# A change to a kernel

A Trainium2 kernel in Tile for eight cores. Each change is traced through the code before it is run; then its result is given, and at the end why.

## The inputs

From the reference program:

~~~python
D_MODEL = 1024
BATCH = 1
SEQ = 2048
DEPTH = 1
CHUNK = 64
NORM_EPS = 1e-6
ATT_HEADS = 8
ATT_HEAD_DIM = 64
ATT_WIDTH = ATT_HEADS * ATT_HEAD_DIM
LEFT_CHUNKS = 8
BAND_CHUNKS = LEFT_CHUNKS + 1
MAX_REL_DIST = 256
N_REL = 2 * MAX_REL_DIST + 1
MLSTM_HEADS = 4
MLSTM_HEAD_DIM = 128
MLSTM_WIDTH = MLSTM_HEADS * MLSTM_HEAD_DIM
CONV_WIDTH = 4
D_FF = 4 * D_MODEL
IN_SIZES = (ATT_WIDTH, ATT_WIDTH, ATT_WIDTH,
            MLSTM_WIDTH, MLSTM_WIDTH, MLSTM_WIDTH, MLSTM_WIDTH,
            MLSTM_HEADS, MLSTM_HEADS,
            D_MODEL, D_MODEL)
D_IN = 3 * ATT_WIDTH + 4 * MLSTM_WIDTH + 2 * MLSTM_HEADS + 2 * D_MODEL
kernel_name = "hybrid_gated_chunkattn_mlstm_block"
_drawn_inputs = setup_float32
def setup_float32(seed: int = 0) -> dict:
    key = jax.random.key(0)
    ks = jax.random.split(key, 16)
    f32 = jnp.float32
    nrm = lambda k, shape, scale: jax.random.normal(k, shape, f32) * scale
    return {
        "x": nrm(ks[0], (BATCH, SEQ, D_MODEL), 1.0),
        "mix_norm_g": 1.0 + nrm(ks[1], (DEPTH, D_MODEL), 0.02),
        "w_in": nrm(ks[2], (DEPTH, D_MODEL, D_IN), D_MODEL ** -0.5),
        "conv_w": nrm(ks[3], (DEPTH, CONV_WIDTH, 2 * MLSTM_WIDTH), CONV_WIDTH ** -0.5),
        "conv_b": nrm(ks[4], (DEPTH, 2 * MLSTM_WIDTH), 0.01),
        "b_igate": nrm(ks[5], (DEPTH, MLSTM_HEADS), 0.1),
        "b_fgate": 3.0 + 3.0 * jax.random.uniform(ks[6], (DEPTH, MLSTM_HEADS), f32),
        "rel_bias": nrm(ks[7], (DEPTH, ATT_HEADS, N_REL), 0.2),
        "mh_norm_g": 1.0 + nrm(ks[8], (DEPTH, MLSTM_WIDTH), 0.02),
        "w_att_proj": nrm(ks[9], (DEPTH, ATT_WIDTH, D_MODEL), ATT_WIDTH ** -0.5),
        "w_mlstm_proj": nrm(ks[10], (DEPTH, MLSTM_WIDTH, D_MODEL), MLSTM_WIDTH ** -0.5),
        "w_out": nrm(ks[11], (DEPTH, D_MODEL, D_MODEL), D_MODEL ** -0.5),
        "ffn_norm_g": 1.0 + nrm(ks[12], (DEPTH, D_MODEL), 0.02),
        "w_up": nrm(ks[13], (DEPTH, D_MODEL, D_FF), D_MODEL ** -0.5),
        "w_down": nrm(ks[14], (DEPTH, D_FF, D_MODEL), D_FF ** -0.5),
        "final_norm_g": 1.0 + nrm(ks[15], (D_MODEL,), 0.02),
    }
def setup_float32(seed=0):
    import zlib
    import numpy as np
    out = dict(_drawn_inputs(seed))
    spreads = {}
    factors = {'mix_norm_g': 4.739,
     'conv_b': 64.0,
     'b_igate': 200.0,
     'rel_bias': 6.763,
     'mh_norm_g': 78.421,
     'ffn_norm_g': 11.096,
     'final_norm_g': 22.894}
    for name, (base, spread) in spreads.items():
        noise = np.random.default_rng([zlib.crc32(name.encode()), seed]).standard_normal(out[name].shape)
        drawn = base * np.exp(spread * noise) if base else spread * noise
        out[name] = __import__('jax').numpy.asarray(drawn.astype(out[name].dtype))
    for name, factor in factors.items():
        out[name] = (out[name] * factor).astype(out[name].dtype)
    return out
def setup_inputs():
    return {k: jnp.asarray(v).astype(jnp.bfloat16) for k, v in setup_float32(0).items()}
~~~

## The kernel

This version passes the check below. Parts that the changes do not touch are left out, as marked.

~~~python
import math
import numpy as np
import concourse.bass as bass
from concourse import mybir
from concourse.libnrt import CoreAddress
from concourse.replica_groups import get_dma_mask_from_physical, logical_to_physical_core_id
F32 = mybir.dt.float32
BF16 = mybir.dt.bfloat16
ACT = mybir.ActivationFunctionType
ALU = mybir.AluOpType
AX = mybir.AxisListType
ENG = mybir.EngineType
GROUPS = [list(range(8))]
# ... lines 14 to 20 stand in the diff
    dst = logical_to_physical_core_id(l - l % 8 + rank, arm.node_id_4)
    a = CoreAddress.from_physical(dst)
    mask = get_dma_mask_from_physical(src, dst)
    return dict(pid=a.pnc, routing_id=a.rid, dma_engine_mask=mask), bin(mask).count("1")
def arrivals(arm, rank):
    l = arm.logical
    dst = logical_to_physical_core_id(l, arm.node_id_4)
    src = logical_to_physical_core_id(l - l % 8 + rank, arm.node_id_4)
    return bin(get_dma_mask_from_physical(src, dst)).count("1")
def kernel(tc, ins, outs):
    nc = tc.nc
    pools = []
    def open_pool(cm):
        p = cm.__enter__()
        pools.append(cm)
        return p
    def close_pool():
        pools.pop().__exit__(None, None, None)
# ... lines 39 to 46 stand in the diff
    dram = open_pool(tc.tile_pool(name="dram", bufs=1, space=bass.MemoryType.DRAM))
    mid = open_pool(tc.sbuf_pool(name="mid", bufs=1))
    work = open_pool(tc.sbuf_pool(name="work", bufs=2))
    rt = np.zeros((8, 24), np.float32)
    for r in range(8):
        rt[r, 0:8] = [0.0 if q < r else NEG for q in range(8)]
        rt[r, 8:16] = [1.0 if q < r else 0.0 for q in range(8)]
        rt[r, 16] = 0.0 if r == 0 else 1.0
        rt[r, 17] = NEG if r < 2 else 0.0
        rt[r, 18] = NEG if r < 1 else 0.0
    rtab = nc.inline_tensor(rt, name="rank_mask")
    ct = np.zeros((P, 4, P), np.float32)
    ct[:, 0, :] = np.eye(P)
    ct[:, 1, :] = np.eye(P)[::-1]
# ... lines 61 to 124 stand in the diff
    nc.vector.tensor_copy(out=idb[:], in_=idf)
    lnsc = math.log(1.0 / math.sqrt(128.0))
# ... lines 127 to 133 stand in the diff
    xn = mid.tile([P, 2, 1024], BF16, name="xn", tag="Q")
    xnT = act.tile([P, 8, 260], BF16, name="xnT")
    parT = const.tile([P, 60], F32, name="parT")
    jks = mid.tile([P, 2, 1032], BF16, name="jks", tag="N")
# ... lines 138 to 148 stand in the diff
            nc.tensor.transpose(tp[:, k, :], xn[:, i, k * P:(k + 1) * P], idb[:])
        o = slice(3 + i * P, 3 + (i + 1) * P)
# ... lines 151 to 167 stand in the diff
                             start=(k == 0), stop=(k == 7))
        return ps
    def tokM(wt, i, ps):
        for k in range(8):
# ... lines 172 to 184 stand in the diff
    nc.gpsimd.tensor_copy(out=gbc[:], in_=gbr[:])
    parh = const.tile([P, 40], F32, name="parh")
    nc.gpsimd.tensor_scalar(out=parh[:], in0=parT[:, 8:48], scalar1=0.5, scalar2=None, op0=ALU.mult)
# ... lines 188 to 209 stand in the diff
    av(0)
    for f in range(4):
        ps = featT(wk, f, 256, 3, mm())
        nc.vector.tensor_copy(out=kvs[:, f * 256:(f + 1) * 256], in_=ps[:, 0:256])
    av(1)
    band(0)
    band(1)
    for arm in tc.SwitchCoreId([ENG.Pool]):
        r = arm.logical % 8
        for d in (1, 2):
            rt_, _ = route(arm, (r + d) % 8)
            cc_kv.remote_dma(halo[:, 2 - d, :], kvs[:], remote_sem=cc_kv.sems[d - 1], **rt_)
        for d in (1, 2):
            cc_kv.wait_inc(cc_kv.sems[d - 1], arrivals(arm, (r - d) % 8), acquire=[halo[:, 2 - d, :]])
    kv_cm.__exit__(None, None, None)
    stall = mid.tile([P, 8, 532], BF16, name="stall")
    st_cm = tc.collective(replica_groups=GROUPS, shared_outs=[stall[:]], sems=1, stream="st")
    cc_st = st_cm.__enter__()
# ... lines 228 to 235 stand in the diff
    fr = mid.tile([4, 256], F32, name="fr")
# ... lines 237 to 259 stand in the diff
    conv = []
    def u_conv(wt, f, F):
        ps = featT(wt, f, 259, 0, mm())
        nc.scalar.copy(out=raw[:, F, 0:259], in_=ps[:, 0:259])
        cv = work.tile([P, 256], F32, name="cv", tag="cv", bufs=4)
        def center():
            nc.scalar.activation(out=cv[:], in_=ps[:, 3:259], func=ACT.Identity, scale=cwh[:, 3, F:F + 1], bias=cbh[:, F:F + 1])
        t0 = work.tile([P, 2, 256], F32, name="t0", tag="t0", bufs=3)
        for j in range(2):
            nc.gpsimd.tensor_tensor(out=t0[:, j, :], in0=raw[:, F, j:j + 256], in1=cwh[:, j, F:F + 1].to_broadcast([P, 256]), op=ALU.mult)
        nc.gpsimd.tensor_tensor(out=t0[:, 0, :], in0=t0[:, 0, :], in1=t0[:, 1, :], op=ALU.add)
        def taps():
            nc.vector.scalar_tensor_tensor(out=cv[:], in0=raw[:, F, 2:258], scalar=cwh[:, 2, F:F + 1], in1=cv[:],
                                           op0=ALU.mult, op1=ALU.add)
            nc.vector.tensor_add(out=cv[:], in0=cv[:], in1=t0[:, 0, :])
        def silu():
            th = work.tile([P, 256], F32, name="th", tag="th", bufs=2)
# ... lines 277 to 281 left out
    def half_tok(wt, i, c):
        ps = mm()
        for k in range(8):
            nc.tensor.matmul(ps[:, 0:256], lhsT=xnT[:, k, 3 + i * P:3 + (i + 1) * P], rhs=wt[:, k, c * 256:(c + 1) * 256],
                             start=(k == 0), stop=(k == 7))
        return ps
    def u_mv(i, c):
        ps = half_tok(wmv, i, c)
        nc.scalar.copy(out=v1[:, i, 2 * c:2 * c + 2, 0:128], in_=ps[:, 0:256].rearrange("p (h d) -> p h d", h=2))
    def u_mo(i, c):
        ps = half_tok(wmo, i, c)
        sl = so[:, i, c * 256:(c + 1) * 256]
        nc.scalar.activation(out=sl, in_=ps[:, 0:256], func=ACT.Tanh, scale=0.5)
        later.append(lambda: nc.vector.tensor_scalar(out=sl, in0=sl, scalar1=1.0, scalar2=None, op0=ALU.add))
    gw = {}
    def u_gate(b, f):
        if f % 4 == 0:
# ... lines 299 to 319 stand in the diff
        t = st_[p]
        s_t, mx = t["s"][hh], t["mx"]
        nc.vector.tensor_tensor_reduce(out=s_t[:, 0:640], in0=s_t[:, 0:640], in1=bq[i][:, 2 * f + hh, :], scale=1.0, scalar=-3.0e38,
                                       op0=ALU.add, op1=ALU.max, accum_out=mx[:, 0, hh:hh + 1])
        nc.vector.tensor_scalar(out=mx[:, 1, hh:hh + 1], in0=mx[:, 0, hh:hh + 1], scalar1=-1.0, scalar2=None, op0=ALU.mult)
    def a_exp(p, hh):
        t = st_[p]
        s_t, mx = t["s"][hh], t["mx"]
        pe = work.tile([P, 640], BF16, name="pe", tag="pe", bufs=4)
        nc.scalar.activation(out=pe[:], in_=s_t[:, 0:640], func=ACT.Exp, bias=mx[:, 1, hh:hh + 1], accum_out=mx[:, 2, hh:hh + 1])
        t["pe"][hh] = pe
    def a_tr(p, hh):
        t = st_[p]
        pt = ps1.tile([P, 5, P], BF16, name="pt", tag="pt", bufs=1)
        for n in range(5):
            nc.tensor.transpose(pt[:, n, :], t["pe"][hh][:, n * P:(n + 1) * P], idb[:])
# ... lines 336 to 343 stand in the diff
        t["pT"][hh] = pT
    def a_pv(p):
        i, f = divmod(p, 4)
        t = st_.pop(p)
        mx = t["mx"]
        o_t = mm("o")
        for hh in range(2):
            h = 2 * f + hh
            for n in range(5):
                g = n + i
                b, half = (halo[:, g // 2, :], g % 2) if g < 4 else (kvs[:, :], g - 4)
                vv = b[:, 1024 + half * 512 + h * 64:1024 + half * 512 + (h + 1) * 64]
                nc.tensor.matmul(o_t[:, hh * 64:(hh + 1) * 64], lhsT=t["pT"][hh][:, n, :], rhs=vv, start=(n == 0), stop=(n == 4))
        nc.vector.reciprocal(out=mx[:, 3, :], in_=mx[:, 2, :])
        nc.vector.tensor_tensor(out=on[i][:, f * P:(f + 1) * P].rearrange("p (a d) -> p a d", a=2),
                                in0=o_t[:, 0:P].rearrange("p (a d) -> p a d", a=2),
                                in1=mx[:, 3, :].unsqueeze(2).to_broadcast([P, 2, 64]), op=ALU.mult)
    def att_out(i):
        at = mm("at")
        for f in range(4):
            nc.tensor.matmul(at[:, f * P:(f + 1) * P], lhsT=on[i][:, f * P:(f + 1) * P], rhs=jb[:], start=True, stop=True)
        nc.scalar.copy(out=attT[:, :, i * P:(i + 1) * P], in_=at[:].rearrange("p (f t) -> p f t", f=4))
    def conv_turn():
        todo = conv[:]
        conv.clear()
        for taps, silu in todo:
            taps()
        for taps, silu in todo:
            silu()
# ... lines 373 to 379 stand in the diff
        a_tr(p, 0)
        if n < 8:
# ... lines 382 to 407 stand in the diff
    nbm = mid.tile([P, 4, 2, P], F32, name="nbm")
    col = const.tile([P, 2, 3, 4], F32, name="col")
    acol = const.tile([P, 2, 4], F32, name="acol")
    wcol = const.tile([P, 2, 4], F32, name="wcol")
    def gate_scan():
        nc.vector.scalar_tensor_tensor(out=fr[:], in0=fr[:], scalar=0.0, in1=ab[:], op0=ALU.min, op1=ALU.subtract)
        nc.vector.tensor_tensor_scan(out=R[:, 2, :], data0=onesr[:], data1=fr[:], initial=0.0, op0=ALU.mult, op1=ALU.add)
        nc.vector.tensor_sub(out=R[:, 0, :], in0=gs[0:4, :], in1=R[:, 2, :])
        nc.vector.tensor_tensor_scan(out=R[:, 1, :], data0=onesr[:], data1=R[:, 0, :], initial=-3.0e38, op0=ALU.mult, op1=ALU.max)
        nc.vector.tensor_scalar(out=R[:, 3, :], in0=R[:, 1, :], scalar1=-1.0, scalar2=None, op0=ALU.mult)
        gd = dram.tile([4, 512], F32, name="gd")
        nc.sync.dma_start(out=gd[:], in_=R[:, 2:4, :].rearrange("p a b -> p (a b)"))
        gda = gd[:]
        nc.sync.dma_start(out=nbB[:], in_=bass.AP(tensor=gda.tensor, offset=gda.offset + 256, ap=[[0, P], [512, 4], [1, 256]]))
        nc.sync.dma_start(out=ends[:].rearrange("p h a -> p (h a)"), in_=bass.AP(tensor=gda.tensor, offset=gda.offset + 255, ap=[[0, P], [256, 8]]))
    jb = const.tile([P, P], BF16, name="jb")
# ... lines 424 to 444 left out
    def state_k():
        for i in range(2):
            nc.vector.tensor_tensor(out=wv1[:, i, :, :], in0=v1[:, i, :, :],
                                    in1=wcol[:, i, :].unsqueeze(2).to_broadcast([P, 4, 129]), op=ALU.mult)
            tpk = mm("tpk", BF16)
            for h in range(4):
                nc.tensor.transpose(tpk[:, h * P:(h + 1) * P], qc[:, 4 + h, i * P:(i + 1) * P], idb[:])
            nc.scalar.copy(out=kM[:, i, :], in_=tpk[:, 0:512])
    def state_send():
        for hp in range(2):
            ps = mm()
            for hh in range(2):
                h = hp * 2 + hh
                for i in range(2):
                    nc.tensor.matmul(ps[:, hh * 129:(hh + 1) * 129], lhsT=kM[:, i, h * P:(h + 1) * P], rhs=wv1[:, i, h, :],
                                     start=(i == 0), stop=(i == 1))
            nc.vector.tensor_copy(out=stt_[:, hp * 258:(hp + 1) * 258], in_=ps[:, 0:258])
        inc = cc_st.remote_dma_broadcast_einops(stall[:], stt_[:], remote_sem=cc_st.sems[0], repeat="R p f -> S p R f")
        cc_st.wait_inc(cc_st.sems[0], inc, acquire=[stall[:]])
        st_cm.__exit__(None, None, None)
# ... lines 465 to 469 left out
    def combine():
# ... lines 471 to 495 left out
    def combine_high():
        nc.scalar.activation(out=wr[:, 0:7, :], in_=wr[:, 0:7, :], func=ACT.Exp)
        nc.scalar.activation(out=tsc[:], in_=tsc[:], func=ACT.Exp, scale=-1.0)
        g = nc.gpsimd
        for r in range(7):
            src = stall[:, r, 258:516].rearrange("p (h c) -> p h c", h=2)
            wb = wr[:, r, 2:4].unsqueeze(2).to_broadcast([P, 2, 129])
            g.tensor_tensor(out=cab[:, 1 if r else 0, 2:4, :], in0=src, in1=wb, op=ALU.mult)
            if r:
                g.tensor_tensor(out=cin[:, 2:4, :] if r == 6 else cab[:, 0, 2:4, :], in0=cab[:, 0, 2:4, :], in1=cab[:, 1, 2:4, :], op=ALU.add)
    def combine_low():
        for h in range(2):
            c = cab[:, 0, h, :]
            nc.vector.tensor_scalar(out=c, in0=stall[:, 0, h * 129:(h + 1) * 129], scalar1=wr[:, 0, h:h + 1], scalar2=None, op0=ALU.mult)
            for r in range(1, 7):
                nc.vector.scalar_tensor_tensor(out=cin[:, h, :] if r == 6 else c, in0=stall[:, r, h * 129:(h + 1) * 129],
                                               scalar=wr[:, r, h:h + 1], in1=c, op0=ALU.mult, op1=ALU.add)
    def mlstm_intra(h):
        dd = work.tile([P, 3, P], BF16, name="dd", tag="dd")
        nc.scalar.activation(out=dd[:, 0, :], in_=nbm[:, h, 0, :], func=ACT.Exp, bias=acol[:, 0, h:h + 1])
        nc.scalar.activation(out=dd[:, 1, :], in_=nbB[:, h, P:2 * P], func=ACT.Exp, bias=acol[:, 0, h:h + 1])
        nc.scalar.activation(out=dd[:, 2, :], in_=nbm[:, h, 1, :], func=ACT.Exp, bias=acol[:, 1, h:h + 1])
# ... lines 518 to 524 stand in the diff
            nc.tensor.matmul(nm_[:, 0:129], lhsT=pm[:, 0, :], rhs=v1[:, 0, h, :], start=True, stop=True)
            nc.tensor.matmul(nm_[:, 129:258], lhsT=pm[:, 1, :], rhs=v1[:, 0, h, :], start=True, stop=False)
            nc.tensor.matmul(nm_[:, 129:258], lhsT=pm[:, 2, :], rhs=v1[:, 1, h, :], start=False, stop=True)
# ... lines 528 to 534 stand in the diff
    def mlstm_inter(i):
        for hp in range(2):
            ps = mm("qc_")
            for hh in range(2):
                h = hp * 2 + hh
                nc.tensor.matmul(ps[:, hh * 129:(hh + 1) * 129], lhsT=qc[:, h, i * P:(i + 1) * P], rhs=cin[:, h, :], start=True, stop=True)
            for hh in range(2):
                h = hp * 2 + hh
                nc.vector.scalar_tensor_tensor(out=hs[:, i, h, :], in0=ps[:, hh * 129:(hh + 1) * 129], scalar=tsc[:, 0, i, h:h + 1],
                                               in1=numl[:, i, h, :], op0=ALU.mult, op1=ALU.add)
                jk = work.tile([P, P], BF16, name="jk2", tag="jk2")
                nc.scalar.activation(out=jk[:], in_=hs[:, i, h, 0:128], func=ACT.Square, accum_out=dn[:, 0, i, h:h + 1])
    def mlstm_norm(i):
        hso = work.tile([P, 512], F32, name="hso", tag="hso", bufs=1)
# ... lines 549 to 555 left out
        nc.vector.tensor_scalar(out=d0, in0=d0, scalar1=1.0 / 128, scalar2=1e-6, op0=ALU.mult, op1=ALU.add)
        rsqrt(dn[:, 2, i, :], d0, 4)
# ... lines 558 to 560 left out
        for h in range(4):
            nc.vector.tensor_scalar(out=ml[:, i, h * P:(h + 1) * P], in0=hso[:, h * P:(h + 1) * P], scalar1=dn[:, 3, i, h:h + 1],
                                    scalar2=None, op0=ALU.mult)
    def mlstm_tr(i):
        tpm = mm("tpm", BF16)
        for h in range(4):
# ... lines 567 to 636 stand in the diff
    close_pool()
    close_pool()
    late = open_pool(tc.sbuf_pool(name="late", bufs=1))
    wlate = open_pool(tc.sbuf_pool(name="wlate", bufs=7))
    work = open_pool(tc.sbuf_pool(name="work3", bufs=2))
    ps3 = open_pool(tc.psum_pool(name="ps3", bufs=1))
    wsrc[0] = wlate
    def m3(nm="m3", dt=F32):
        return ps3.tile([P, 512 if dt == F32 else 1024], dt, name=nm, tag="m3", bufs=5)
# ... lines 646 to 656 stand in the diff
    x2T = late.tile([P, 8, 256], BF16, name="x2T")
    s2 = const.tile([P, 2], F32, name="s2")
    def wout(i, c):
        ps = m3()
        for k in range(8):
            nc.tensor.matmul(ps[:], lhsT=yT[:, k, i * P:(i + 1) * P], rhs=wo[k // 4][:, k % 4, c * 512:(c + 1) * 512],
                             start=(k == 0), stop=(k == 7))
        sl = slice(c * 512, (c + 1) * 512)
        nc.vector.scalar_tensor_tensor(out=x2b[:, i, sl], in0=ps[:], scalar=0.5, in1=xt[:, i, sl], op0=ALU.mult, op1=ALU.add)
        nc.vector.scalar_tensor_tensor(out=x2[:, i, sl], in0=ps[:], scalar=0.5, in1=xt[:, i, sl], op0=ALU.mult, op1=ALU.add)
    def x2_transpose(i, c):
        tp = m3("tp", BF16)[:, 0:512].rearrange("p (k t) -> p k t", k=4)
        for k in range(4):
            nc.tensor.transpose(tp[:, k, :], x2b[:, i, c * 512 + k * P:c * 512 + (k + 1) * P], idb[:])
        nc.vector.tensor_tensor(out=x2T[:, c * 4:(c + 1) * 4, i * P:(i + 1) * P], in0=tp,
                                in1=fgT[:, c * 4:(c + 1) * 4].unsqueeze(2).to_broadcast([P, 4, P]), op=ALU.mult)
# ... lines 673 to 680 left out
    def up(wt, j, f, t0, t1):
        ps = m3()
# ... lines 683 to 711 left out
        wsrc[0] = wlate if j < 5 else wpool
# ... lines 713 to 726 left out
    def send(j, src, n, stores):
        dst = late.tile([P, 8, n], BF16, name=f"oall{j}")
        with tc.collective(replica_groups=GROUPS, shared_outs=[dst[:]], sems=1, stream=f"o{j}") as cc:
            for arm in tc.SwitchCoreId([ENG.Pool]):
                r = arm.logical % 8
                if r:
                    rt_, _ = route(arm, 0)
                    cc.remote_dma(dst[:, r, :], src, remote_sem=cc.sems[0], **rt_)
# ... lines 735 to 794 left out
~~~

## The check

Each version is built for the chip and then run in the instruction-level simulator with its race detector on. The run must end, and the outputs must be finite and agree with the reference within bounds. A version can fail by a data race, a semaphore race, a deadlock, NaN or inf, wrong values, a read of memory that it has not written, or a refusal by the build. The simulator fills memory that was never written with NaN and refuses most reads of bytes that still belong to an earlier tile. Tile gives a tile its slot at its first write; tiles of one tag take their slots in the order in which the code first writes them, while other ready work may be reordered; a deadlock over slots is found when the kernel is built.

## Change 1, to the kernel above

~~~diff
--- before.py
+++ after.py
@@ -14,7 +14,7 @@
 NEG = -1.0e30
 P = 128
 def input_shard_spec():
-    return {}
+    return {"x": (None, ("core_a", "core_b", "hbm"), None)}
 def route(arm, rank):
     l = arm.logical
     src = logical_to_physical_core_id(l, arm.node_id_4)
@@ -39,8 +39,6 @@
     x_d = ins["x"]
     wi = ins["w_in"][0, :, :]
     out_d = outs[0]
-    pid = nc.partition_id()
-    spid = nc.sync.partition_id()
     const = open_pool(tc.sbuf_pool(name="const", bufs=1))
     act = open_pool(tc.sbuf_pool(name="act", bufs=1))
     wpool = open_pool(tc.sbuf_pool(name="wpool", bufs=4))
@@ -61,64 +59,88 @@
     ct[:, 2, :] = np.where(np.arange(P)[None, :] >= np.arange(P)[:, None], 0.0, NEG)
     ct[:, 3, :] = (np.arange(P)[None, :] % 64 == np.arange(P)[:, None] % 64) / 1024.0
     ctt = nc.inline_tensor(ct.reshape(P, 4 * P), name="consts")
+    idt = nc.inline_tensor(np.eye(P).astype(np.float32), name="ident")
     regA = tc.manual_schedule()
     regA.__enter__()
-    kvs = mid.tile([P, 2048], BF16, name="kvs")
-    halo = mid.tile([P, 2, 2048], BF16, name="halo")
+    kvs = mid.tile([P, 2072], BF16, name="kvs")
+    halo = mid.tile([P, 2, 2072], BF16, name="halo")
     kv_cm = tc.collective(replica_groups=GROUPS, shared_outs=[halo[:]], sems=2, stream="kv")
     cc_kv = kv_cm.__enter__()
     warm = const.tile([P, 1], F32, name="warm")
     nc.vector.memset(warm[:], 0.0)
-    nc.scalar.activation(out=warm[:], in_=warm[:], func=ACT.Exp)
     xt = act.tile([P, 2, 1024], BF16, name="xt")
-    for i in range(2):
-        nc.sync.dma_start(out=xt[:, i, :], in_=x_d[0, bass.ds(pid * 256 + i * P, P), :])
+    nc.sync.dma_start(out=xt[:, 0, :], in_=x_d[0, 0:P, :])
+    nc.scalar.dma_start(out=xt[:, 1, :], in_=x_d[0, P:2 * P, :])
     ctab = const.tile([P, 4, P], F32, name="ctab")
-    nc.scalar.dma_start(out=ctab[:].rearrange("p a b -> p (a b)"), in_=ctt[:, :])
+    rb = const.tile([8, 513], BF16, name="rb")
+    nc.scalar.dma_start(out=rb[:], in_=ins["rel_bias"][0, :, :])
+    nc.scalar.dma_start(out=ctab[:, 0, :], in_=idt[:, :])
     par = const.tile([48, P], BF16, name="par")
     par2 = const.tile([12, P], BF16, name="par2")
     nc.scalar.dma_start(out=par[0:8, :], in_=ins["mix_norm_g"][0, :].rearrange("(k p) -> k p", p=P))
     nc.scalar.dma_start(out=par[8:40, :], in_=ins["conv_w"][0, :, :].flatten().rearrange("(k p) -> k p", p=P))
     nc.scalar.dma_start(out=par[40:48, :], in_=ins["conv_b"][0, :].rearrange("(k p) -> k p", p=P))
+    nc.scalar.activation(out=warm[:], in_=warm[:], func=ACT.Exp)
     offs = dict(aq=0, ak=512, av=1024, mq=1536, mk=2048, mv=2560, mo=3072, gate=3584, ga=3592, gm=4616)
     wsrc = [wpool]
-    def load_cols(src, c0, nm, after=None):
+    def load_cols(src, c0, nm, after=None, parts=1):
         t = wsrc[0].tile([P, 8, 512], BF16, name=nm, tag="w")
-        d = nc.sync.dma_start(out=t[:], in_=src[:, c0:c0 + 512].rearrange("(k p) c -> p k c", p=P))
-        if after is not None:
-            tc.add_manual_dep(d.ins, after.ins.name, mybir.DependencyInfo(mybir.DependencyClass.Sync, mybir.DependencyReason.DATA),
-                              reason="behind the send of k and v")
+        n = 8 // parts
+        for q in range(parts):
+            d = nc.sync.dma_start(out=t[:, q * n:(q + 1) * n, :], in_=src[q * n * P:(q + 1) * n * P, c0:c0 + 512].rearrange("(k p) c -> p k c", p=P))
+            if after is not None:
+                behind(d, after)
         return t
+    def behind(d, after):
+        tc.add_manual_dep(d.ins, after.ins.name, mybir.DependencyInfo(mybir.DependencyClass.Sync, mybir.DependencyReason.DATA),
+                          reason="behind the send of k and v")
     def load_rows(src, r0, nm):
         t = wsrc[0].tile([P, 4, 1024], BF16, name=nm, tag="w")
         nc.sync.dma_start(out=t[:], in_=src[r0:r0 + 512, :].rearrange("(k p) c -> p k c", p=P))
         return t
-    wv = load_cols(wi, offs["av"], "wv")
-    wk = load_cols(wi, offs["ak"], "wk")
-    xhs = mid.tile([P, 2, 1024], BF16, name="xhs", tag="H")
-    xh = xhs[0:3, 0, :]
-    prev = ((pid + 7) % 8) * 256 + 253
-    nc.sync.dma_start(out=xh, in_=x_d[0, bass.ds(prev, 3), :])
-    rm = const.tile([P, 24], F32, name="rm")
-    nc.sync.dma_start(out=par2[0:4, :], in_=ins["mh_norm_g"][0, :].rearrange("(k p) -> k p", p=P))
-    nc.sync.dma_start(out=par2[4:12, :], in_=ins["ffn_norm_g"][0, :].rearrange("(k p) -> k p", p=P))
-    nc.sync.dma_start(out=rm[:], in_=rtab[bass.ds(pid, 1), :].to_broadcast([P, 24]))
+    wv = load_cols(wi, offs["av"], "wv", parts=2)
     mhalf = const.tile([P, 8], F32, name="mhalf")
     nc.gpsimd.memset(mhalf[:], -0.5)
+    rv = const.tile([8, 768], BF16, name="rv")
+    nc.gpsimd.tensor_copy(out=rv[:, 0:384], in_=rb[:, 512:513].to_broadcast([8, 384]))
+    nc.gpsimd.tensor_copy(out=rv[:, 383:767], in_=rb[:, 129:513][:, ::-1])
+    nc.gpsimd.tensor_copy(out=rv[:, 767:768], in_=rb[:, 129:130])
     gbr = const.tile([36, 1], BF16, name="gbr")
     nc.gpsimd.memset(gbr[:], 0.0)
     wgp = const.tile([P, 8, 36], BF16, name="wgp")
     nc.gpsimd.memset(wgp[:], 0.0)
     onesr = const.tile([4, 256], F32, name="onesr")
     nc.gpsimd.memset(onesr[:], 1.0)
-    rb = const.tile([8, 513], BF16, name="rb")
-    nc.gpsimd.dma_start(out=rb[:], in_=ins["rel_bias"][0, :, :])
-    rv = const.tile([8, 768], BF16, name="rv")
-    nc.gpsimd.tensor_copy(out=rv[:, 0:384], in_=rb[:, 512:513].to_broadcast([8, 384]))
-    nc.gpsimd.tensor_copy(out=rv[:, 383:767], in_=rb[:, 129:513][:, ::-1])
-    nc.gpsimd.tensor_copy(out=rv[:, 767:768], in_=rb[:, 129:130])
+    v1 = mid.tile([P, 2, 4, 129], BF16, name="v1")
+    nc.gpsimd.memset(v1[:, :, :, 128:129], 1.0)
+    bq = [mid.tile([P, 8, 640], BF16, name=f"bq{i}") for i in range(2)]
+    for i in range(2):
+        nc.gpsimd.memset(bq[i][64:128, :, 576:640], NEG)
+        nc.gpsimd.memset(bq[i][0:64, :, 0:64], NEG)
+    rvd = dram.tile([8, 768], BF16, name="rvd")
+    nc.sync.dma_start(out=rvd[:], in_=rv[:])
     wg = const.tile([P, 8, 8], BF16, name="wg")
-    nc.gpsimd.dma_start(out=wg[:], in_=wi[:, 3584:3592].rearrange("(k p) c -> p k c", p=P))
+    wk = load_cols(wi, offs["ak"], "wk")
+    base = rvd[:]
+    cb8 = const.tile([P, 8], BF16, name="cb8")
+    nc.sync.dma_start(out=bq[1][:, :, 256:576], in_=bass.AP(tensor=base.tensor, offset=base.offset + 256, ap=[[1, P], [768, 8], [1, 320]]))
+    nc.sync.dma_start(out=bq[1][0:64, :, 576:640], in_=bass.AP(tensor=base.tensor, offset=base.offset + 576, ap=[[1, 64], [768, 8], [1, 64]]))
+    nc.sync.dma_start(out=cb8[:], in_=bass.AP(tensor=base.tensor, offset=base.offset, ap=[[0, P], [768, 8]]))
+    rm = const.tile([P, 24], F32, name="rm")
+    spid = nc.sync.partition_id()
+    nc.sync.dma_start(out=rm[:], in_=rtab[bass.ds(spid, 1), :].to_broadcast([P, 24]))
+    nc.sync.dma_start(out=wg[:], in_=wi[:, 3584:3592].rearrange("(k p) c -> p k c", p=P))
+    nc.sync.dma_start(out=gbr[0:4, :], in_=ins["b_igate"][0, :].unsqueeze(1))
+    nc.sync.dma_start(out=gbr[32:36, :], in_=ins["b_fgate"][0, :].unsqueeze(1))
+    wq = load_cols(wi, offs["aq"], "wq")
+    wmk = wsrc[0].tile([P, 8, 512], BF16, name="wmk", tag="w")
+    def load_mk(c):
+        return nc.sync.dma_start(out=wmk[:, :, c * 256:(c + 1) * 256],
+                                 in_=wi[:, offs["mk"] + c * 256:offs["mk"] + (c + 1) * 256].rearrange("(k p) c -> p k c", p=P))
+    load_mk(0)
+    nc.sync.dma_start(out=par2[0:4, :], in_=ins["mh_norm_g"][0, :].rearrange("(k p) -> k p", p=P))
+    nc.sync.dma_start(out=par2[4:12, :], in_=ins["ffn_norm_g"][0, :].rearrange("(k p) -> k p", p=P))
+    nc.sync.dma_start(out=ctab[:, 1:4, :].rearrange("p a b -> p (a b)"), in_=ctt[:, P:4 * P])
     idf = ctab[:, 0, :]
     cmask = ctab[:, 2, :]
     idb = const.tile([P, P], BF16, name="idb")
@@ -127,7 +149,14 @@
     def rsqrt(out, in_, n, np_=P):
         nc.gpsimd.tensor_tensor(out=out, in0=in_, in1=mhalf[0:np_, 0:n], op=ALU.pow)
     ps1 = open_pool(tc.psum_pool(name="ps1", bufs=1))
+    S = ps1.tile([P, 2048], F32, name="S")
+    turn = [0, False]
     def mm(nm="mm", dt=F32):
+        turn[0] += 1
+        if turn[1] and turn[0] % 2:
+            b = turn[0] // 2 % 4
+            t = S[:, b * 512:(b + 1) * 512]
+            return t if dt == F32 else t.bitcast(dt)
         return ps1.tile([P, 512 if dt == F32 else 1024], dt, name=nm, tag="mm", bufs=3)
     ss = const.tile([P, 2], F32, name="ss")
     rstd = const.tile([P, 2], F32, name="rstd")
@@ -138,11 +167,6 @@
     gT = parT[:, 0:8]
     mgT = parT[:, 48:52]
     fgT = parT[:, 52:60]
-    def norm_scale(i):
-        nc.vector.tensor_scalar(out=ss[:, i:i + 1], in0=ss[:, i:i + 1], scalar1=1.0 / 1024, scalar2=1e-6,
-                                op0=ALU.mult, op1=ALU.add)
-        rsqrt(rstd[:, i:i + 1], ss[:, i:i + 1], 1)
-        nc.vector.tensor_scalar(out=xn[:, i, :], in0=xt[:, i, :], scalar1=rstd[:, i:i + 1], scalar2=None, op0=ALU.mult)
     def norm_transpose(i):
         tp = mm("tp", BF16)[:].rearrange("p (k c) -> p k c", k=8)
         for k in range(8):
@@ -151,17 +175,18 @@
         nc.vector.tensor_tensor(out=xnT[:, 0:5, o], in0=tp[:, 0:5, :], in1=gT[:, 0:5].unsqueeze(2).to_broadcast([P, 5, P]), op=ALU.mult)
         for k in range(5, 8):
             nc.scalar.activation(out=xnT[:, k, o], in_=tp[:, k, :], func=ACT.Copy, scale=gT[:, k:k + 1])
-    for i in range(2):
-        nc.scalar.activation(out=jks[:, i, 0:1024], in_=xt[:, i, :], func=ACT.Square, accum_out=ss[:, i:i + 1])
+    nc.scalar.activation(out=jks[:, 0, 0:1024], in_=xt[:, 0, :], func=ACT.Square, accum_out=ss[:, 0:1])
+    nc.vector.tensor_tensor_reduce(out=jks[:, 1, 0:1024], in0=xt[:, 1, :], in1=xt[:, 1, :], scale=1.0, scalar=0.0,
+                                   op0=ALU.mult, op1=ALU.add, accum_out=ss[:, 1:2])
     pp = mm("pp", BF16)
     nc.tensor.transpose(pp[:, 0:48], par[:], idb[0:48, 0:48])
+    nc.vector.tensor_scalar(out=ss[:], in0=ss[:], scalar1=1.0 / 1024, scalar2=1e-6, op0=ALU.mult, op1=ALU.add)
+    rsqrt(rstd[:], ss[:], 2)
     nc.vector.tensor_copy(out=parT[:, 0:48], in_=pp[:, 0:48])
-    norm_scale(0)
-    norm_scale(1)
+    for i in range(2):
+        nc.vector.tensor_scalar(out=xn[:, i, :], in0=xt[:, i, :], scalar1=rstd[:, i:i + 1], scalar2=None, op0=ALU.mult)
     norm_transpose(0)
     norm_transpose(1)
-    nc.gpsimd.dma_start(out=gbr[0:4, :], in_=ins["b_igate"][0, :].unsqueeze(1))
-    nc.gpsimd.dma_start(out=gbr[32:36, :], in_=ins["b_fgate"][0, :].unsqueeze(1))
     def featT(wt, f, n, c0, ps):
         for k in range(8):
             nc.tensor.matmul(ps[:, 0:n], lhsT=wt[:, k, f * P:(f + 1) * P], rhs=xnT[:, k, c0:c0 + n],
@@ -172,13 +197,7 @@
             nc.tensor.matmul(ps[:, 0:512], lhsT=xnT[:, k, 3 + i * P:3 + (i + 1) * P], rhs=wt[:, k, :],
                              start=(k == 0), stop=(k == 7))
         return ps
-    sh = const.tile([3, 2], F32, name="sh")
-    xnh = xhs[0:3, 1, :]
-    nc.scalar.activation(out=jks[0:3, 0, 0:1024], in_=xh, func=ACT.Square, accum_out=sh[:, 0:1])
-    nc.vector.tensor_scalar(out=sh[:, 0:1], in0=sh[:, 0:1], scalar1=1.0 / 1024, scalar2=1e-6, op0=ALU.mult, op1=ALU.add)
-    rsqrt(sh[:, 1:2], sh[:, 0:1], 1, 3)
-    nc.vector.tensor_mul(out=sh[:, 1:2], in0=sh[:, 1:2], in1=rm[0:3, 16:17])
-    nc.vector.tensor_scalar(out=xnh, in0=xh, scalar1=sh[:, 1:2], scalar2=None, op0=ALU.mult)
+    nc.gpsimd.tensor_copy(out=kvs[:, 2048:2072].rearrange("p (k c) -> p k c", c=3), in_=xnT[:, :, 256:259])
     nc.gpsimd.tensor_copy(out=wgp[:, :, 0:4], in_=wg[:, :, 0:4])
     nc.gpsimd.tensor_copy(out=wgp[:, :, 32:36], in_=wg[:, :, 4:8])
     gbc = const.tile([36, 1], F32, name="gbc")
@@ -188,22 +207,20 @@
     cwh = parh[:, 0:32].rearrange("p (j k) -> p j k", j=4)
     cbh = parh[:, 32:40]
     mgh = const.tile([P, 4], F32, name="mgh")
-    wq = load_cols(wi, offs["aq"], "wq")
-    rvd = dram.tile([8, 768], BF16, name="rvd")
-    nc.sync.dma_start(out=rvd[:], in_=rv[:])
-    base = rvd[:]
-    toep = bass.AP(tensor=base.tensor, offset=base.offset + 256, ap=[[1, P], [768, 8], [1, 384]])
-    bq = [mid.tile([P, 8, 640], BF16, name=f"bq{i}") for i in range(2)]
-    cb8 = const.tile([P, 8], BF16, name="cb8")
-    nc.sync.dma_start(out=bq[1][:, :, 256:640], in_=toep)
-    nc.sync.dma_start(out=cb8[:], in_=bass.AP(tensor=base.tensor, offset=base.offset, ap=[[0, P], [768, 8]]))
     def band(i):
-        segs = ((0, 256, 17), (256, 512, 18), (512, 640, 19)) if i == 0 else ((0, 128, 17), (128, 256, 18), (256, 384, 18))
-        for (c0, c1, m) in segs:
-            src = cb8[:].unsqueeze(2).to_broadcast([P, 8, c1 - c0]) if c1 <= 256 else bq[1][:, :, c0:c1]
-            nc.vector.tensor_scalar(out=bq[i][:, :, c0:c1], in0=src, scalar1=rm[:, m:m + 1], scalar2=None, op0=ALU.add)
-        nc.vector.memset(bq[i][64:128, :, 576:640], NEG)
-        nc.vector.memset(bq[i][0:64, :, 0:64], NEG)
+        def seg(p0, p1, c0, c1, m):
+            src = cb8[p0:p1, :].unsqueeze(2).to_broadcast([p1 - p0, 8, c1 - c0]) if c1 <= 256 else bq[1][p0:p1, :, c0:c1]
+            nc.vector.tensor_scalar(out=bq[i][p0:p1, :, c0:c1], in0=src, scalar1=rm[p0:p1, m:m + 1], scalar2=None, op0=ALU.add)
+        seg(64, P, 0, 64, 17)
+        if i == 0:
+            seg(0, P, 64, 256, 17)
+            seg(0, P, 256, 512, 18)
+            nc.vector.tensor_copy(out=bq[0][:, :, 512:576], in_=bq[1][:, :, 512:576])
+            nc.vector.tensor_copy(out=bq[0][0:64, :, 576:640], in_=bq[1][0:64, :, 576:640])
+        else:
+            seg(0, P, 64, 128, 17)
+            seg(0, P, 128, 256, 18)
+            seg(0, P, 256, 384, 18)
     def av(i):
         ps = tokM(wv, i, mm())
         nc.scalar.copy(out=kvs[:, 1024 + i * 512:1024 + (i + 1) * 512], in_=ps[:])
@@ -228,8 +245,8 @@
     gps = mm("gps")
     for k in range(8):
         gmm = nc.tensor.matmul(gps[0:36, 0:256], lhsT=wgp[:, k, :], rhs=xnT[:, k, 3:259], start=(k == 0), stop=(k == 7))
-    wmk = load_cols(wi, offs["mk"], "wmk", after=gmm)
-    wmv = load_cols(wi, offs["mv"], "wmv")
+    behind(load_mk(1), gmm)
+    wmv = load_cols(wi, offs["mv"], "wmv", after=gmm)
     wmq = load_cols(wi, offs["mq"], "wmq")
     gs = mid.tile([36, 256], F32, name="gs")
     nc.vector.tensor_scalar(out=gs[:], in0=gps[0:36, 0:256], scalar1=gbc[:], scalar2=None, op0=ALU.add)
@@ -237,23 +254,21 @@
     nc.vector.tensor_copy(out=fr[:], in_=gs[32:36, :])
     ab = mid.tile([4, 256], F32, name="ab")
     nc.vector.scalar_tensor_tensor(out=ab[:], in0=fr[:], scalar=-1.0, in1=fr[:], op0=ALU.mult, op1=ALU.max)
+    nc.scalar.activation(out=ab[:], in_=ab[:], func=ACT.Exp, scale=-1.0)
+    nc.scalar.activation(out=ab[:], in_=ab[:], func=ACT.Ln, bias=1.0)
+    nc.scalar.activation(out=warm[:], in_=warm[:], func=ACT.Exp, scale=0.0)
     qT = mid.tile([P, 4, 256], BF16, name="qT")
     for f in range(4):
         ps = featT(wq, f, 256, 3, mm())
-        nc.scalar.activation(out=qT[:, f, :].rearrange("p (i t) -> p i t", i=2)[:, :, ::-1],
-                             in_=ps[:, 0:256].rearrange("p (i t) -> p i t", i=2), func=ACT.Copy, scale=0.125)
-        if f == 1:
-            nc.scalar.activation(out=ab[:], in_=ab[:], func=ACT.Exp, scale=-1.0)
-            nc.scalar.activation(out=ab[:], in_=ab[:], func=ACT.Ln, bias=1.0)
-    tph = mm("tph", BF16)[:, 0:32].rearrange("p (k c) -> p k c", k=8)
-    for k in range(8):
-        nc.tensor.transpose(tph[:, k, 0:3], xnh[:, k * P:(k + 1) * P], idb[0:3, 0:3])
-    nc.vector.tensor_tensor(out=xnT[:, :, 0:3], in0=tph[:, :, 0:3],
-                            in1=gT.unsqueeze(2).to_broadcast([P, 8, 3]), op=ALU.mult)
+        qo = qT[:, f, :].rearrange("p (i t) -> p i t", i=2)[:, :, ::-1]
+        qi = ps[:, 0:256].rearrange("p (i t) -> p i t", i=2)
+        if f < 2:
+            nc.vector.tensor_scalar(out=qo, in0=qi, scalar1=0.125, scalar2=None, op0=ALU.mult)
+        else:
+            nc.scalar.activation(out=qo, in_=qi, func=ACT.Copy, scale=0.125)
+    nc.scalar.activation(out=xnT[:, :, 0:3], in_=halo[:, 1, 2048:2072].rearrange("p (k c) -> p k c", c=3), func=ACT.Copy, scale=rm[:, 16:17])
     raw = mid.tile([P, 8, 260], BF16, name="raw", tag="B")
     qc = mid.tile([P, 8, 256], BF16, name="qc", tag="Q")
-    v1 = mid.tile([P, 2, 4, 129], BF16, name="v1")
-    nc.gpsimd.memset(v1[:, :, :, 128:129], 1.0)
     so = mid.tile([P, 2, 512], BF16, name="so")
     tg = [act.tile([P, 8, 256], BF16, name=f"tg{b}") for b in range(2)]
     later = []
@@ -299,21 +314,22 @@
             gw[b] = load_cols(wi, (offs["ga"], offs["gm"])[b] + (f // 4) * 512, f"wg{b}{f // 4}")
         ps = featT(gw[b], f % 4, 256, 3, mm())
         nc.scalar.activation(out=tg[b][:, f, :], in_=ps[:, 0:256], func=ACT.Tanh, scale=0.5)
-    attT = act.tile([P, 4, 256], BF16, name="attT")
+    attT = mid.tile([P, 4, 256], BF16, name="attT")
     on = [mid.tile([P, 512], BF16, name=f"on{i}") for i in range(2)]
     st_ = {}
     def a_scores(p):
         i, f = divmod(p, 4)
-        s_t = [ps1.tile([P, 1024], F32, name=f"s{hh}", tag="s", bufs=2) for hh in range(2)]
+        s_t = [S[:, 1024 * hh:1024 * hh + 640] for hh in range(2)]
         if i == 0:
-            runs = [(512, 640, kvs[:, :], 0), (0, 256, halo[:, 0, :], 0), (256, 512, halo[:, 1, :], 0)]
+            src = [(kvs[:, :], 0, 4, 5), (halo[:, 0, :], 0, 0, 2), (halo[:, 1, :], 0, 2, 4)]
         else:
-            runs = [(384, 512, kvs[:, :], 0), (512, 640, kvs[:, :], 128), (0, 128, halo[:, 0, :], 128), (128, 384, halo[:, 1, :], 0)]
-        for (c0, c1, src, o) in runs:
+            src = [(halo[:, 0, :], 128, 0, 1), (halo[:, 1, :], 0, 1, 3), (kvs[:, :], 0, 3, 4), (kvs[:, :], 128, 4, 5)]
+        for (t, o, b0, b1) in src:
             for hh in range(2):
                 p0 = hh * 64
-                nc.tensor.matmul(s_t[hh][:, c0:c1], lhsT=qT[p0:p0 + 64, f, i * P:(i + 1) * P],
-                                 rhs=src[p0:p0 + 64, f * 256 + o:f * 256 + o + (c1 - c0)], start=True, stop=True)
+                a = f * 256 + o
+                nc.tensor.matmul(s_t[hh][:, b0 * P:b1 * P], lhsT=qT[p0:p0 + 64, f, i * P:(i + 1) * P],
+                                 rhs=t[p0:p0 + 64, a:a + (b1 - b0) * P], start=True, stop=True)
         st_[p] = dict(s=s_t, mx=work.tile([P, 4, 2], F32, name="mx", tag="mx", bufs=3), pe=[None, None], pT=[None, None])
     def a_max(p, hh):
         i, f = divmod(p, 4)
@@ -336,8 +352,8 @@
         t["pt"] = pt
     def a_cp(p, hh):
         t = st_[p]
-        pT = work.tile([P, 5, P], BF16, name="pT", tag="pT", bufs=3)
-        if hh == 0:
+        pT = work.tile([P, 5, P], BF16, name="pT", tag="pT", bufs=4)
+        if hh == 0 or p >= 5:
             nc.vector.tensor_copy(out=pT[:], in_=t["pt"][:])
         else:
             nc.scalar.copy(out=pT[:], in_=t["pt"][:])
@@ -373,7 +389,7 @@
         for fn in later:
             fn()
         later.clear()
-    def att_step(p, u1=None, u2=None):
+    def att_step(p, u1, u2, u3):
         n = p + 1
         if n < 8:
             a_scores(n)
@@ -382,26 +398,26 @@
             a_max(n, 0)
             a_exp(n, 0)
         a_cp(p, 0)
-        c1 = u1() if u1 else None
+        before = conv[:]
+        conv.clear()
+        c1 = u1()
+        if c1:
+            c1()
         if n < 8:
             a_max(n, 1)
-        old = conv[:-1] if c1 else conv[:]
-        new = conv[-1:] if c1 else []
+            a_exp(n, 1)
+        if p:
+            a_pv(p - 1)
+        u2()
         a_tr(p, 1)
         a_cp(p, 1)
-        if n < 8:
-            a_exp(n, 1)
-        if c1:
-            c1()
-        conv[:] = old
+        began = conv[:]
+        conv[:] = before
         conv_turn()
-        conv[:] = new
-        c2 = u2() if u2 else None
-        if c2:
-            c2()
-        a_pv(p)
+        conv[:] = began
+        u3()
     R = mid.tile([P, 1032], F32, name="R", tag="R")[0:4, 0:1024].rearrange("p (a b) -> p a b", a=4)
-    nbB = mid.tile([P, 4, 256], F32, name="nbB", tag="H")
+    nbB = mid.tile([P, 4, 256], F32, name="nbB")
     ends = const.tile([P, 4, 2], F32, name="ends")
     stt_ = mid.tile([P, 532], BF16, name="stt_")
     sts = stt_[:, 516:532].bitcast(F32)
@@ -518,7 +534,7 @@
         sT = mm("sT")
         nc.tensor.matmul(sT[:, 0:256], lhsT=qc[:, 4 + h, 0:128], rhs=qc[:, h, :], start=True, stop=True)
         nc.tensor.matmul(sT[:, 256:384], lhsT=qc[:, 4 + h, 128:256], rhs=qc[:, h, 128:256], start=True, stop=True)
-        pm = work.tile([P, 3, P], BF16, name="pm", tag="pm")
+        pm = work.tile([P, 3, P], BF16, name="pm", tag="pm", bufs=4)
         nc.vector.tensor_tensor(out=pm[:], in0=sT[:, 0:384].rearrange("p (a b) -> p a b", a=3), in1=dd[:], op=ALU.mult)
         def out():
             nm_ = mm("nm")
@@ -528,7 +544,7 @@
             for i in range(2):
                 nc.scalar.activation(out=numl[:, i, h, :], in_=nm_[:, i * 129:(i + 1) * 129], func=ACT.Copy, scale=tsc[:, 1, i, h:h + 1])
         return out
-    mlT = mid.tile([P, 4, 256], BF16, name="mlT")
+    mlT = act.tile([P, 4, 256], BF16, name="mlT")
     dn = const.tile([P, 4, 2, 4], F32, name="dn")
     hs = mid.tile([P, 2, 4, 129], F32, name="hs", tag="B")
     ml = mid.tile([P, 2, 512], BF16, name="ml", tag="kM")
@@ -567,70 +583,62 @@
             nc.tensor.transpose(tpm[:, h * P:(h + 1) * P], ml[:, i, h * P:(h + 1) * P], idb[:])
         nc.vector.tensor_tensor(out=mlT[:, :, i * P:(i + 1) * P], in0=tpm[:, 0:512].rearrange("p (h t) -> p h t", h=4),
                                 in1=mgh[:].unsqueeze(2).to_broadcast([P, 4, P]), op=ALU.mult)
-    gu = [lambda b=b, f=f: u_gate(b, f) for b in (1, 0) for f in range(8)]
+    gu = [lambda b=b, f=f: u_gate(b, f) for b in (0, 1) for f in range(8)]
     gi = iter(gu)
     def g(n=1):
         for _ in range(n):
             next(gi)()
+    def u_none():
+        pass
+    gate_scan()
+    u_conv(wmk, 0, 4)()
+    u_conv(wmk, 1, 5)()
     a_scores(0)
     for hh in range(2):
         a_max(0, hh)
         a_exp(0, hh)
-    gate_scan()
-    c = u_conv(wmk, 0, 4)
-    c()
-    att_step(0, lambda: u_conv(wmk, 1, 5), lambda: u_conv(wmk, 2, 6))
     wmo = load_cols(wi, offs["mo"], "wmo")
-    att_step(1, lambda: u_conv(wmk, 3, 7), lambda: u_mv(0, 0))
+    att_step(0, lambda: u_conv(wmk, 2, 6), lambda: u_mv(0, 0), lambda: u_mv(0, 1))
     gate_cols()
-    att_step(2, lambda: u_mv(0, 1), lambda: u_mv(1, 0))
+    att_step(1, lambda: u_conv(wmk, 3, 7), lambda: u_mv(1, 0), lambda: u_mv(1, 1))
     gate_w()
-    att_step(3, lambda: u_conv(wmq, 0, 0), lambda: u_mv(1, 1))
+    att_step(2, lambda: u_conv(wmq, 0, 0), lambda: u_mo(0, 0), lambda: u_mo(0, 1))
+    state_k()
+    att_step(3, lambda: u_conv(wmq, 1, 1), lambda: u_mo(1, 0), lambda: u_mo(1, 1))
+    state_send()
+    att_step(4, lambda: u_conv(wmq, 2, 2), g, g)
+    att_step(5, lambda: u_conv(wmq, 3, 3), g, g)
     att_out(0)
-    att_step(4, lambda: u_conv(wmq, 1, 1), state_k)
-    state_send()
-    att_step(5, lambda: u_conv(wmq, 2, 2), lambda: u_mo(0, 0))
-    att_step(6, lambda: u_conv(wmq, 3, 3), lambda: u_mo(0, 1))
-    att_step(7, lambda: u_mo(1, 0), lambda: u_mo(1, 1))
-    conv_turn()
-    g(2)
-    combine()
-    combine_high()
-    o0 = mlstm_intra(0)
+    outs_ = []
+    att_step(6, g, g, lambda: (g(), combine(), combine_high()))
+    outs_.append(mlstm_intra(0))
+    att_step(7, g, lambda: (g(), combine_low(), outs_.append(mlstm_intra(1))), g)
+    a_pv(7)
+    turn[1] = True
+    outs_.append(mlstm_intra(2))
+    outs_.append(mlstm_intra(3))
+    g()
+    for o in outs_:
+        o()
     att_out(1)
     g()
-    o1 = mlstm_intra(1)
-    combine_low()
-    g()
-    o0()
-    g()
-    o2 = mlstm_intra(2)
-    o1()
-    g()
-    o3 = mlstm_intra(3)
-    o2()
-    g()
-    o3()
-    g()
     mlstm_inter(0)
+    mlstm_inter(1)
     g()
     mlstm_norm(0)
-    mlstm_inter(1)
-    g(2)
     mlstm_norm(1)
-    g(2)
-    mlstm_tr(0)
     g(3)
-    mlstm_tr(1)
+    wa = load_rows(ins["w_att_proj"][0, :, :], 0, "wa")
     wm = load_rows(ins["w_mlstm_proj"][0, :, :], 0, "wm")
-    wa = load_rows(ins["w_att_proj"][0, :, :], 0, "wa")
     y2T = act.tile([P, 8, 256], BF16, name="y2T")
     yT = act.tile([P, 8, 256], BF16, name="yT")
     for f in range(8):
-        pm_ = mm("pm_")
+        if f in (4, 6):
+            mlstm_tr(f // 2 - 2)
+        pa = mm("pa")
         for k in range(4):
-            nc.tensor.matmul(pm_[:, 0:256], lhsT=wm[:, k, f * P:(f + 1) * P], rhs=mlT[:, k, :], start=(k == 0), stop=(k == 3))
-        nc.vector.scalar_tensor_tensor(out=y2T[:, f, :], in0=tg[1][:, f, :], scalar=1.0, in1=pm_[:, 0:256], op0=ALU.add, op1=ALU.mult)
+            nc.tensor.matmul(pa[:, 0:256], lhsT=wa[:, k, f * P:(f + 1) * P], rhs=attT[:, k, :], start=(k == 0), stop=(k == 3))
+        nc.vector.scalar_tensor_tensor(out=y2T[:, f, :], in0=tg[0][:, f, :], scalar=1.0, in1=pa[:, 0:256], op0=ALU.add, op1=ALU.mult)
     wo = [load_rows(ins["w_out"][0, :, :], 512 * r, f"wo{r}") for r in range(2)]
     regA.__exit__(None, None, None)
     close_pool()
@@ -646,11 +654,11 @@
     regC = tc.manual_schedule(engines={ENG.PE})
     regC.__enter__()
     for f in range(8):
-        pa = m3("pa")
+        pm_ = m3("pm_")
         for k in range(4):
-            nc.tensor.matmul(pa[:, 0:256], lhsT=wa[:, k, f * P:(f + 1) * P], rhs=attT[:, k, :], start=(k == 0), stop=(k == 3))
+            nc.tensor.matmul(pm_[:, 0:256], lhsT=wm[:, k, f * P:(f + 1) * P], rhs=mlT[:, k, :], start=(k == 0), stop=(k == 3))
         y1 = work.tile([P, 256], BF16, name="y1", tag="y1", bufs=3)
-        nc.vector.scalar_tensor_tensor(out=y1[:], in0=tg[0][:, f, :], scalar=1.0, in1=pa[:, 0:256], op0=ALU.add, op1=ALU.mult)
+        nc.vector.scalar_tensor_tensor(out=y1[:], in0=tg[1][:, f, :], scalar=1.0, in1=pm_[:, 0:256], op0=ALU.add, op1=ALU.mult)
         nc.vector.tensor_add(out=yT[:, f, :], in0=y1[:], in1=y2T[:, f, :])
     x2 = late.tile([P, 2, 1024], F32, name="x2")
     x2b = late.tile([P, 2, 1024], BF16, name="x2b", tag="xb")
~~~

### Trace

1. Hunks in the diff's order.
 - `input_shard_spec` shards `x` on its row axis; global `pid` is removed and `spid` moves to a later line.
 - `kvs` and `halo` widen to 2072 columns. The `xt`, `rb`, `par` and `ctab` loads change queue; `idt` is new; `load_cols` gains `parts`; weight loads are reordered.
 - `bq` is partly filled by memset and two smaller DMAs. The `xhs`/`sh` halo computation is removed.
 - `S` `[P,2048]` F32 in PSUM replaces tag `s`; `mm` alternates onto it once `turn[1]` is set.
 - Norm statistics for tile 1 go to VectorE. `band` is split by partition halves.
 - `xnT[:, :, 0:3]` now comes from `halo`.
 - `att_step` is reordered with `a_pv` one step late; `pT` gets 4 buffers, `pm` 4. `attT` moves to `mid`, `mlT` to `act`; the order of projections is swapped.

2. Sharded input. `x_d[0, 0:P, :]` and `x_d[0, P:2 * P, :]` read 256 local rows, which is 2048/8. Does any printed line still index x by rank? The halo load `bass.ds(prev, 3)` is removed, and no printed line uses `pid`. The rank table now uses `spid`, defined immediately before. The mapping of the axis names onto ranks, and uses in left-out lines, cannot be seen.

3. Token halo. `kvs[:, 2048:2072]` viewed as 8×3 receives `xnT[:, :, 256:259]`, the local tokens 253..255, since token t sits at column 3+t. GpSimd writes it from SBUF to SBUF, which is legal, and the code places it ahead of the `remote_dma` from `kvs[:]`. For d=1 the destination is `halo[:, 1, :]`, so each core holds rank r−1's three tokens there, already scaled by g. The read `halo[:, 1, 2048:2072]` stands after `wait_inc(..., acquire=[halo[:, 2 - d, :]])`. The scale `rm[:,16:17]` is 0 on rank 0, and rank 7's finite data times 0 is 0. Its first reader is `featT(wt, f, 259, 0, ...)`, later in the code. This replaces the old recomputation with the same values.

4. Who writes the removed names? `xh`, `xnh`, `sh` and `tph` have no printed reader left. Tag `H` has lost `xhs`, and `nbB` now has its own tag of the same 4096 bytes, so space there is unchanged.

5. Statistics. `tensor_tensor_reduce` squares `xt[:,1,:]` into bf16 `jks`, with its accumulator in F32 `ss[:,1:2]`; both inputs start in one quadrant. Could the bf16 output trip a precision check? The sum itself lands in F32, so it keeps full width. `rsqrt(rstd[:], ss[:], 2)` uses `mhalf[0:128,0:2]`, which was memset earlier in the code. Both columns of `ss` have writers before the scaling.

6. Bias bands. The old Toeplitz read ran 384 columns from offset 256. The new one runs 320 from 256, plus 64 from 576 on partitions 0..63; 256+320=576 matches, and the maximum index is 576+63+63=702 within a row of 768. Partitions 64..127 of 576:640 and 0..63 of 0:64 are NEG from GpSimd. For i=0 the segments cover 0:64 (upper half), 64:256, 256:512, 512:576 and 576:640 (lower half), which with the memsets makes all 640. For i=1 columns 0:64, 64:128, 128:256 and 256:384 are done and 384:640 stays raw. `band(0)` reads `bq[1][256:512]` before `band(1)` adds the mask in place to 256:384, so nothing is counted twice. Column 19 of `rm` was zero, so the plain copies equal the old segment.

7. PSUM. `S` is 8192 bytes, 4 banks; `mm` takes 3; `pt` (1280 bytes) takes 1: 8 in all. hh=0 writes 0:640 in banks 0 and 1, hh=1 writes 1024:1664 in banks 2 and 3. For i=0 the blocks are 4–5, 0–2, 2–4; for i=1 they are 0–1, 1–3, 3–4, 4–5: none crosses column 512. Does the pair of row tiles ever meet in a bank? The two halves never share one, which meets the Trainium skill's PSUM rule that different row tiles may not write one bank × quadrant together.

8. `mm` after `turn[1] = True`. This is set after `a_pv(7)`, when all `a_scores` and `a_exp` are already in the code. An odd count returns a 512-column slice of `S`, one bank, bitcast to 1024 bf16 where asked. Callers slice it or apply `[:]`, which an access pattern takes; `sts` already bitcasts such a view. Reuse of a bank is ordered against earlier readers as accesses of one tile. In `nm_` the accumulating pair on 129:258 is issued back to back, with no other start in that bank between them.

9. Weight slots, 4 in tag `w`: wv0, wk1, wq2, wmk3, then wmv on wk, wmq on wv, wmo on wq. All prior readers precede: `av(1)`, the wk loop, the q loop. `load_mk(1)` and `wmv` wait on `gmm`, which stands earlier on PE and needs only `xnT` and `wgp`. Gate weights: wg00 on wmk in step 4 (last use step 1), wg01 on wmv in step 6, wg10 on wmo in step 7 (last use step 3), wg11 on wmq. Calls of `g` number 2+2+3+3+1+1+1+3 = 16, the length of `gu`. `wa`, `wm`, `wo0` and `wo1` follow the four gate tiles.

10. Rotating tiles. Before `a_pv(p-1)` the live `mx` are p−1, p, n: 3 of 3. `pT` has p−1's two and p's one, then after the pv p's second: within 4. `pe` holds p's two and n's two: 4 of 4. `t0` in step 0 holds convolutions 4, 5 and 6: 3 of 3, and the `conv_turn` on `before` then frees two, so step 1's write has a slot. `cv` peaks at 3 of 4. `pm` holds four before the `outs_` loop, with 4 buffers; `dd` is read within each `mlstm_intra`. Every slot request has its release earlier in the code, so no cycle appears.

11. Data order across steps. k's last convolution starts in step 1 and finishes in step 2's `conv_turn`, before `state_k`. v1 is complete in step 1, and `gate_w` precedes. q's last convolution starts in step 5 and is finished in step 6 before its `u3`, so `mlstm_intra(0)` reads a complete `qc`. `att_out(0)` after step 5 needs `a_pv(0..3)`, done by step 4. `combine` follows the `wait_inc` in `state_send` after step 3. `combine_low` in step 7 precedes `mlstm_inter`.

12. Lifetimes. `attT` in `mid` is last read by the `pa` loop before `close_pool()`. `mlT` is read afterwards by the `pm_` loop and now lives in `act`; both are 2048 bytes. y2T uses `tg[0]`, complete after eight gate calls. `mlstm_tr(0)` and `mlstm_tr(1)` come at f=4 and f=6. `ctab[:, 1:4]` arrives by a later DMA placed ahead of its users, and `ctab[:,0]` by `idt`.

13. Weighing. No fault was found on the printed lines. Space grows by about 3 KiB and the total cannot be formed; the shard axis order and left-out uses of `pid` remain unseen. The riskiest new access is the token halo read, closed by `acquire=[halo[:, 2 - d, :]]`; next is `S` reuse, closed by the late `turn[1] = True`. The forecast is that the version passes.

Verdict before the run: it passes the check (chance of passing: 77 in 100).

### Result

The version passed the check.

## Why change 1 passed

A near version deadlocked:

~~~text
concourse.bass_interp.DeadlockException: Deadlock detected!
Tile wo0_3549 (needed by I-3550, InstDMACopy from kernel.py::99) is waiting for a slot of tag 'w' of pool 'wpool' (bufs=4); all of that tag's slots are held by wa_3488, wg10_3256, wg11_3420, wm_3490.
Tile pm_3329 (needed by I-3330, InstTensorTensor from kernel.py::541) is waiting for a slot of tag 'pm' (without tag= or offset=, a tile's tag is its name) of pool 'work' (bufs=2); all of that tag's slots are held by pm_3236, pm_3289.
If the tiles on a line above must be live at the same time, raise bufs= for their tag or give some of them another tag.
[cut]
~~~

From that version to this one (the hunks that bear on the fault; 5 others are left out):

~~~diff
--- before.py
+++ after.py
@@ -538,5 +535,5 @@
         nc.tensor.matmul(sT[:, 0:256], lhsT=qc[:, 4 + h, 0:128], rhs=qc[:, h, :], start=True, stop=True)
         nc.tensor.matmul(sT[:, 256:384], lhsT=qc[:, 4 + h, 128:256], rhs=qc[:, h, 128:256], start=True, stop=True)
-        pm = work.tile([P, 3, P], BF16, name="pm", tag="pm")
+        pm = work.tile([P, 3, P], BF16, name="pm", tag="pm", bufs=4)
         nc.vector.tensor_tensor(out=pm[:], in0=sT[:, 0:384].rearrange("p (a b) -> p a b", a=3), in1=dd[:], op=ALU.mult)
         def out():
~~~

The place closest to breaking is the `outs_` sequence. Four `mlstm_intra` calls each write a `pm` tile, and none of those tiles is read until `for o in outs_:` runs their `out()` matmuls. So four `pm` tiles are live before the first release. The line that keeps this right is `pm = work.tile([P, 3, P], BF16, name="pm", tag="pm", bufs=4)`.

The near version lacks `bufs=4`, so the tag has the pool's two slots. Its message says `pm_3329` waits for a slot of tag 'pm' (bufs=2), held by `pm_3236` and `pm_3289`. The third tile needs an `out()` that the code places after the fourth intra and a gate call. The rule deciding the case comes from the message: tiles live together need that many slots.

The message's other line, `wo0_3549` waiting behind `wg10_3256` and others, is likely downstream: the gate calls reading `wg10` and `wg11`, and the projections reading `wa` and `wm`, stand partly or wholly behind the blocked `pm`. The message is cut, so the full cycle is not printed. Restoring only `bufs=2` in this version is not run.

The old kernel lived with two slots because `o0()` preceded `mlstm_intra(2)` and `o1()` preceded `mlstm_intra(3)`.

On a chip. No chip run of this version is shown, and a pass in the simulator leaves that open.

The trace in hindsight. The forecast was right. Step 10 decided it: "`pm` holds four before the `outs_` loop, with 4 buffers" is exactly the count the near version fails.

One number there is false: "`pe` holds p's two and n's two: 4 of 4". `a_tr(p, 0)` has read p's first `pe` before `a_exp(n, 0)` writes, so at most three are needed in code order: p's second and n's two. The slot conclusion stands. Step 1 is also wrong to list `par` among the loads that change queue: its three `nc.scalar.dma_start` lines are unchanged by the diff, and nothing in the forecast rests on that.

The pass settles, for this check, the open doubts of step 2 on shard order and unseen uses of `pid`, and the unformed space total of step 13. Step 13 ranked the token halo and `S` reuse above `pm`, the tag that broke the near version.

To carry over. When consumers are collected in a list and run after several producers, count the producer tiles written before the first consumer runs and compare that with the tag's `bufs`, including a pool default where no `bufs=` is given.
